# A change to a kernel

A Trainium2 kernel in raw Bass. Each change is traced through the code before it is run; then its result is given, and at the end why.

## The inputs

From the reference program:

~~~python
D_MODEL = 1024
BATCH = 1
SEQ = 128
DEPTH = 1
DEC_BATCH = 1
DEC_SEQ = 512
PAST_LEN = 128
GRID_W = 64
HG_HEADS = 4
HG_DK = 128
HG_DV = 128
HG_CHUNK = 64
DA_HEADS = 4
DA_DQK = 64
DA_DV = 2 * DA_DQK
Q_BLOCK = 128
N_EXPERTS = 16
EC_CAPACITY = 2
D_FF_EXPERT = 1024
ROPE_BASE = 10000.0
EPS = 1e-6
HG_W = HG_HEADS * HG_DK
HG_WV = HG_HEADS * HG_DV
DA_WQK = DA_HEADS * 2 * DA_DQK
DA_WV = DA_HEADS * DA_DV
SPLIT_SIZES = (HG_W, HG_W, HG_W, HG_WV, HG_WV, DA_WQK, DA_WQK, DA_WV, 2 * D_MODEL)
N_IN = sum(SPLIT_SIZES)
kernel_name = 'hybrid_hgrn2_diffattn_ec_moe_diffusion_step'
_drawn_inputs = setup_inputs
def setup_inputs(seed: int = 0) -> dict:
    key = jax.random.key(seed)
    ks = jax.random.split(key, 26)
    def nrm(k, shape, s):
        return jax.random.normal(k, shape, jnp.float32) * s
    D = D_MODEL
    return {
        'x_prompt': nrm(ks[0], (BATCH, SEQ, D), 1.0),
        'x_sample': nrm(ks[1], (DEC_BATCH, DEC_SEQ, D), 1.0),
        'cache_k': nrm(ks[2], (DEC_BATCH, DEPTH, PAST_LEN, DA_HEADS, 2, DA_DQK), 1.0),
        'cache_v': nrm(ks[3], (DEC_BATCH, DEPTH, PAST_LEN, DA_HEADS, DA_DV), 1.0),
        'state_hgrn': nrm(ks[4], (DEC_BATCH, DEPTH, 2, HG_HEADS, HG_DK, HG_DV), 0.5),
        'c': nrm(ks[5], (DEC_BATCH, D), 1.0),
        'c_ctx': nrm(ks[6], (D,), 1.0),
        'norm1_w': 1.0 + nrm(ks[7], (DEPTH, D), 0.02),
        'norm2_w': 1.0 + nrm(ks[8], (DEPTH, D), 0.02),
        'w_mod': nrm(ks[9], (DEPTH, D, 6 * D), 0.5 * D ** -0.5),
        'b_mod': nrm(ks[10], (DEPTH, 6 * D), 0.02),
        'w_in': nrm(ks[11], (DEPTH, D, N_IN), D ** -0.5),
        'b_gate': nrm(ks[12], (DEPTH, 2 * D), 0.02),
        'hgrn_lb_logits': nrm(ks[13], (2, DEPTH + 1, HG_W), 0.1),
        'hgrn_norm_w': 1.0 + nrm(ks[14], (DEPTH, HG_HEADS, HG_DV), 0.02),
        'qk_norm_w': 1.0 + nrm(ks[15], (DEPTH, 2, DA_DQK), 0.02),
        'diff_lambda': nrm(ks[16], (DEPTH, 4, DA_DQK), 0.1),
        'diff_subln_w': 1.0 + nrm(ks[17], (DEPTH, DA_DV), 0.02),
        'w_branch_hgrn': nrm(ks[18], (DEPTH, HG_WV, D), HG_WV ** -0.5),
        'w_branch_attn': nrm(ks[19], (DEPTH, DA_WV, D), DA_WV ** -0.5),
        'w_out': nrm(ks[20], (DEPTH, D, D), D ** -0.5),
        'router_w': nrm(ks[21], (DEPTH, D, N_EXPERTS), D ** -0.5),
        'w_exp_gate': nrm(ks[22], (DEPTH, N_EXPERTS, D, D_FF_EXPERT), D ** -0.5),
        'w_exp_up': nrm(ks[23], (DEPTH, N_EXPERTS, D, D_FF_EXPERT), D ** -0.5),
        'w_exp_down': nrm(ks[24], (DEPTH, N_EXPERTS, D_FF_EXPERT, D), D_FF_EXPERT ** -0.5),
    }
def setup_inputs(seed=0):
    import zlib
    import numpy as np
    out = dict(_drawn_inputs(seed))
    spreads = {}
    factors = {'cache_k': 3.467,
     'cache_v': 2.863,
     'state_hgrn': 8.0,
     'norm1_w': 3.01,
     'norm2_w': 8.0,
     'b_gate': 8.0,
     'hgrn_norm_w': 8.0,
     'qk_norm_w': 2.776,
     'diff_lambda': 7.664,
     'diff_subln_w': 25.076}
    for name, (base, spread) in spreads.items():
        noise = np.random.default_rng([zlib.crc32(name.encode()), seed]).standard_normal(out[name].shape)
        drawn = base * np.exp(spread * noise) if base else spread * noise
        out[name] = jnp.asarray(drawn.astype(out[name].dtype))
    for name, factor in factors.items():
        out[name] = (out[name] * factor).astype(out[name].dtype)
    return out
~~~

## The kernel

This version passes the check below. Parts that the changes do not touch are left out, as marked.

~~~python
from contextlib import ExitStack
import concourse.bass as bass
from concourse import mybir
F32 = mybir.dt.float32
F32R = mybir.dt.float32r
U32 = mybir.dt.uint32
U8 = mybir.dt.uint8
I32 = mybir.dt.int32
ALU = mybir.AluOpType
ACT = mybir.ActivationFunctionType
AX_X = mybir.AxisListType.X
P = 128
# ... lines 13 to 15 left out
T = NCTX + NLAT
NT = T // P
H = 4
# ... lines 19 to 28 left out
K_ID, K_MASK, K_RESET, K_SEL, K_COS, K_SIN = 0, 128, 128 + 14 * 64, 1664, 2048, 2304
# ... lines 30 to 32 left out
def fused_step(nc, A, outs):
# ... lines 34 to 39 left out
    with ExitStack() as ctx:
        def sem(name):
            return ctx.enter_context(nc.semaphore(name))
        N_ARENA = 30680
        arena = ctx.enter_context(nc.sbuf_tensor("arena", [P, N_ARENA], F32))[:, :]
        top = [0]
        def take(n):
            a = arena[:, top[0]:top[0] + n]
# ... lines 48 to 52 left out
        o_x = top[0]
# ... lines 54 to 57 left out
        sg = sg_flat.rearrange("p (h i n) -> p h i n", h=H, i=NT)
        oh = sg_flat.rearrange("p (h t) -> p h t", h=H)
        oa = take(2560).rearrange("p (h t) -> p h t", h=H)
        mg = arena[:, o_vso + 2560:o_vso + 7680].rearrange("p (c t) -> p c t", c=8)
        const = take(K_N - 14 * 64 + M8)
        o_st = top[0] - 512
# ... lines 64 to 72 left out
        reset = late(K_RESET, T)
# ... lines 74 to 95 left out
        modc = take(96).rearrange("p (q c) -> p q c", c=2)
# ... lines 97 to 100 left out
        ones = arena[:, top[0]:top[0] + P]
        ssq, rsq = take(80).rearrange("p (n e) -> p n e", e=8), take(80).rearrange("p (n e) -> p n e", e=8)
        negh = take(8)
        mx = take(2)
        nm, zz = [take(2) for _ in range(2)], [take(2) for _ in range(2)]
        rz = [take(2) for _ in range(3)]
        mix = take(1)
        sso, rso = take(1), take(1)
        ss5, rs5 = take(5), take(5)
        rmx, rzz, rrz = take(5), take(5), take(5)
        o_mrow = top[0]
        mrow = take(512)
        gst = [take(320) for _ in range(2)]
        state0 = arena[:, o_st:o_st + 1024].rearrange("p (d h e) -> p d h e", d=2, h=H)
        def part(base, n):
            return X[:, base:base + n]
        xnT = part(0, 5120).rearrange("p (k t) -> p k t", k=KD)
# ... lines 118 to 124 stand in the diff
        cv = part(8192, 512)
        ckT = part(8704, 512).rearrange("p (h t) -> p h t", h=H)
        pm = [[part(9216, 640), part(9856, 640)], [part(10496, 640), part(11904, 640)]]
        ATs = part(11136, 640)
        onb = part(11776, 128)
        lamv = part(7680, 256).rearrange("p (r e) -> p r e", r=4)
        lamp = part(7936, 128).rearrange("p (r e) -> p r e", r=2)
        sqq = part(9216, 512)
        qn = part(9728, 512)
        zr = part(10752, 512)
        QB = part(11264, 1280).rearrange("p (d t) -> p d t", d=2)
        sqo = part(8064, 128)
        Fb = part(0, 1280).rearrange("p (d t) -> p d t", d=2)
        Kb = part(1280, 1280).rearrange("p (d t) -> p d t", d=2)
        qh = part(2560, 640)
        bb = part(3200, 1280).rearrange("p (d t) -> p d t", d=2)
# ... lines 141 to 148 left out
        og = [Fb[:, 1, :]] * (H - 1) + [part(10624, 640)]
# ... lines 150 to 159 left out
        G1 = arena[:, o_vso:o_vso + 2048].rearrange("p (c n) -> p c n", c=2)
        m0 = o_vso + 2560
        vals = arena[:, m0 + 128:m0 + 208]
        idxf = arena[:, m0 + 208:m0 + 288]
        idxu = arena[:, m0 + 288:m0 + 368].bitcast(U32)
        gT = arena[:, m0 + 368:m0 + 384]
        iT = arena[:, m0 + 384:m0 + 400].bitcast(U32)
        gcur = arena[:, m0 + 400:m0 + 402]
        icur = arena[:, m0 + 402:m0 + 404].bitcast(U32)
        iscat = arena[:, m0 + 404:m0 + 405].bitcast(U32)
        iscatc = arena[:, m0 + 405:m0 + 406].bitcast(U32)
        iS = arena[:, m0 + 408:m0 + 424].bitcast(U32)
        iC = arena[:, m0 + 424:m0 + 440].bitcast(U32)
        A2f = arena[:, m0 + 512:m0 + 1152].rearrange("p (k t) -> p k t", k=KD)
        B2f = arena[:, m0 + 1152:m0 + 1792].rearrange("p (k t) -> p k t", k=KD)
        G2 = arena[:, m0 + 1792:m0 + 2816]
        xg = arena[:, m0 + 2816:m0 + 3840]
        aa = arena[:, m0 + 3840:m0 + 4864]
# ... lines 178 to 193 left out
        brow = arena[:, o_vso + 2048:o_vso + 2560]
        yq = [v_hg, arena[:, o_vso + 2560:o_vso + 5120].rearrange("p (i n) -> p i n", i=NT)]
# ... lines 196 to 204 left out
        def bank(b):
            return PS[:, 512 * b:512 * b + 512]
# ... lines 207 to 215 left out
        def use(key, pr, units=2, beside=0):
# ... lines 217 to 220 left out
        def piece(key, srcs, split=True):
# ... lines 222 to 227 left out
        def mod_piece(j, s):
            piece(("mod", j, s), [(0, 512, 4, rows(w_mod, 512 * j, 512, 4 * s, 4))], split=False)
        def mod_pieces(j):
            for s in range(2):
                mod_piece(j, s)
        ITER = [(h, i) for h in range(H) for i in range(NT)]
        NI = len(ITER)
        STEPS = []
        FIRST = (0, 2, 1, 3)
        piece(("mod", 0, 0), [(1024, 512, 2, rows(w_mod, 0, 512, 2, 2))], split=False)
        mod_piece(0, 1)
        for j in FIRST[1:]:
            mod_pieces(j)
            if j == 2:
                piece(("tok", 0, 0), [(0, 512, 4, rows(w_in, TOK[0], 512, 0, 4))])
        STEPS += [("mod", 0), ("xT", 0), ("hi", ("tok", 0, 0)), ("mod", 2), ("xT", 1), ("modc", 0), ("xT", 2), ("modc", 2),
                  ("lo", ("tok", 0, 0)),
                  ("mod", 1), ("xT", 3), ("xT", 4), ("hf", 0), ("mod", 3), ("modc", 1), ("modc", 3), ("hf", 1)]
        def gl_piece(c):
            piece(("gl", c), [(0, 256, 8, rows(w_in, C_GL + 256 * c, 256, 0, 8))])
        def head_pieces(h):
            piece(("f", h), [(0, 128, 8, rows(w_in, C_FF + 128 * h, 128, 0, 8)), (1024, 128, 8, rows(w_in, C_FB + 128 * h, 128, 0, 8))])
            piece(("q", h), [(0, 128, 8, rows(w_in, C_HQ + 128 * h, 128, 0, 8))])
        def br_piece(b, n):
            w = A[("w_branch_hgrn", "w_branch_attn")[b]][0]
            piece(("br", b, n), [(0, 512, 4, rows(w, 512 * n, 512, 0, 4))])
        def out_piece(n, s):
# ... lines 255 to 278 stand in the diff
        br_piece(1, 1)
        br_piece(0, 1)
        out_piece(0, 0)
        mod_piece(5, 0)
        out_piece(0, 1)
        mod_piece(5, 1)
        out_piece(1, 0)
        out_piece(1, 1)
        order = [k for k, _, sp in PIECES if sp]
        split(*order[1])
        for n in range(10):
            g, s = n // 2, n % 2
            split(*order[n + 2])
# ... lines 292 to 300 stand in the diff
            STEPS.append(("glv", k // 2, k % 2))
        at_da = {2: ("gl", 2), 4: ("gl", 3), 8: ("gl", 4), 12: ("f", 0), 16: ("q", 0), 19: ("gl", 5)}
        at_half = {n: n + 1 for n in range(-1, 19)} | {20: 20, 21: 21}
        for n in range(-1, NI + 2):
            STEPS.append(("da", n))
            if n - 1 in at_da:
                STEPS.append(("lo", at_da[n - 1]))
            if n in at_da:
                STEPS.append(("hi", at_da[n]))
            if n in at_half:
                half(at_half[n], 3)
                drain(at_half[n])
            if n == 19:
                STEPS.append(("pf", 0, 0, 0))
        def projections(h):
            return [("pf", h, 0, 0), ("pf", h, 0, 1), ("pf", h, 1, 0), ("pf", h, 1, 1), ("pq", h, 0), ("pq", h, 1)]
        STEPS += projections(0)[1:2] + [("f", 0, 0)] + projections(0)[2:4] + [("f", 0, 1)] + projections(0)[4:6]
        STEPS.append(("kb", 0))
        split("f", 1)
        STEPS += [("q", 0), ("qs", 0)]
        half(22, 2)
# ... lines 322 to 328 stand in the diff
            for lv in range(LEVELS):
                STEPS.append(("lev", h, lv))
                if (h, lv) in LEVEL_SPLITS:
                    split(*LEVEL_SPLITS[h, lv])
                if lv == 2 and h:
                    STEPS.append(("oTe", h - 1))
                if todo:
                    STEPS.append(todo.pop(0))
# ... lines 337 to 354 stand in the diff
                    drain(28 + lv // 2)
                if h == H - 1 and lv in (0, 2, 4):
# ... lines 357 to 364 stand in the diff
            STEPS.append(("prep2", h))
            if h + 1 < H:
# ... lines 367 to 374 stand in the diff
            if h + 1 < H:
                STEPS.append(("qs", h + 1))
                k = (25, 27, 28)[h]
                half(k, 3)
                drain(k)
            else:
                STEPS.append(("lo", ("br", 1, 0)))
                STEPS += [("ol", kt) for kt in range(4, 8)]
                STEPS.append(("hi", ("br", 0, 0)))
# ... lines 384 to 391 stand in the diff
        STEPS += [("ol", kt) for kt in range(4)]
        LATE = [4, 5, 10, 11]
        for c in range(8):
            if c >= 2:
                STEPS.append(("my", c))
            if c == 3:
                split("br", 0, 1)
            STEPS.append(("mrg", c))
            if c in (1, 4):
                split(*{1: ("br", 1, 1), 4: ("out", 0, 0)}[c])
            STEPS += [("sum", *p) for p in {0: [(4, 0), (4, 1)], 2: [(4, 2)], 3: [(4, 3)], 4: [(5, 0)], 5: [(5, 1)]}.get(c, ())]
        split("out", 0, 1)
        STEPS += [("sum", 5, 2), ("sum", 5, 3), ("modg", 4)]
        split("out", 1, 0)
        STEPS += [("out", 0, 0), ("out", 0, 1), ("modg", 5)]
# ... lines 407 to 417 left out
        for j in LATE[2:]:
            mod_pieces(j)
        STEPS += [("rt", 2), ("rt", 3), ("hT", 4), ("aff", 0), ("h2e", 4), ("mod", 10), ("rt", 4), ("g2", 10), ("aff", 1), ("eh",),
                  ("mod", 11), ("top",)]
        def modpair(j):
            return j // 2 if j < 4 else {5: 3, 6: 0, 7: 0, 8: 0, 9: 1, 10: 0, 11: 0}.get(j, 2)
        def colpair(j):
            return 2 if j == 9 else 3 if j in (6, 7, 8) else modpair(j)
        def opair(h):
            return 0 if h + 1 < H else 3
        def mrow_of(j):
            return mrow2 if j in (2, 3) else mrow
        for st in STEPS:
            k = st[0]
            if k == "mod":
                j = st[1]
                use(("modrow", j), modpair(j))
            elif k == "g2":
                use(("g2", 10), 1)
            elif k == "modg":
                j = st[1]
                use(("g1", j, 0), modpair(j), 1)
                use(("g1", j, 1), modpair(j), 1, 1)
            elif k == "modc":
                if st[1] == 9:
                    use(("modcol", 9), 2, 1, 1)
                else:
                    use(("modcol", st[1]), colpair(st[1]))
# ... lines 446 to 464 left out
            elif k == "diag":
# ... lines 466 to 476 left out
            elif k == "gl":
                pr = st[3]
                if pr == 3:
                    use(("gl", st[1], st[2]), pr)
                else:
                    use(("gl", st[1], st[2]), pr, 1, 1)
# ... lines 483 to 501 left out
        def begin(pe, key):
            if USE[key][1]:
                pe.wait_ge(free[USE[key][0]], USE[key][1])
        def wrote(ins, key):
            return ins.then_inc(full[USE[key][0]], USE[key][3])
# ... lines 507 to 514 left out
        s_sum, s_bias = sem("s_sum"), sem("s_bias")
# ... lines 516 to 541 left out
        s_icq, s_xgm, s_rt, s_ebl2, s_tbl = (sem(n) for n in ("s_icq", "s_xgm", "s_rt", "s_ebl2", "s_tbl"))
        s_er = [sem(f"s_er{s}") for s in range(NRE)]
        s_eh, s_el, s_eu = sem("s_eh"), sem("s_el"), sem("s_eu")
        s_icp, s_gath, s_xgT, s_xgf, s_xgh, s_xgl = (sem(n) for n in ("s_icp", "s_gath", "s_xgT", "s_xgf", "s_xgh", "s_xgl"))
        s_gt_e, s_up, s_dn, s_silu, s_a, s_aT, s_afc, s_ahi, s_alo, s_y, s_scat, s_gcp = (sem(n) for n in (
            "s_gt_e", "s_up", "s_dn", "s_silu", "s_a", "s_aT", "s_afc", "s_ahi", "s_alo", "s_y", "s_scat", "s_gcp"))
        rawfill = {}
        count = [0] * NRAW
        for n, (key, srcs, split) in enumerate(PIECES):
            count[n % NRAW] += 16 * len(srcs)
            rawfill[key] = count[n % NRAW]
        modno = {}
        for key, srcs, split in PIECES:
            if not split:
                modno[key] = len(modno) + 1
        used, nw, nr = {}, 0, 0
# ... lines 558 to 564 stand in the diff
                    used[key] = (s_rused, nr)
                else:
                    used[key] = (full[modpair(key[1])], USE[("modrow", key[1])][2])
            elif k in ("tok", "out"):
                if k == "out" and key[1] == 1:
                    used[key] = (full[0], USE["ot", NT - 1][2])
                elif key[2] == 0:
                    nw += 1
                    used[key] = (s_wused, nw)
                else:
                    used[key] = (full[2], USE[(k, key[1], 4)][2])
            elif k == "f":
                used[key] = (full[0], USE[("f", key[1], 1)][2])
            elif k == "q":
                used[key] = (full[1], USE[key][2])
            elif k == "gl":
                pr, _, made, _ = USE["gl", 2 * key[1] + 1, 1]
                used[key] = (full[pr], made)
            elif k == "br":
                c = 4 * key[2] + 3
                u = ("mx", "my")[key[1]], c
                used[key] = (full[USE[u][0]], USE[u][2])
# ... lines 587 to 594 left out
        for part in ("hi", "lo"):
            assert [st[1] for st in STEPS if st[0] in ("sp", part)] == SPLITS
        def gl_bank(c, b):
            pr = USE["gl", c, b][0]
# ... lines 599 to 610 left out
        def crossed(base, lv, mine):
            n, half = T * (2 << lv) // P, 64 >> lv
            off = o_x + base + (half if mine else 0)
            row = n - 1 if mine else n + 1
            a = arena[:, off:off + 2 * row * half].rearrange("p (d m b) -> p d m b", d=2, b=half)
# ... lines 616 to 618 left out
        def _(sp):
# ... lines 620 to 628 left out
            def load(n):
                key, srcs, split = PIECES[n]
                if n >= NRAW:
# ... lines 632 to 634 left out
                    else:
                        sp.wait_ge(*used[old])
                for off, cols, k, src in srcs:
                    dst = raw[n % NRAW][:, off:off + cols * k].rearrange("p (k n) -> p k n", k=k)
                    sp.dma_start(dst, src).then_inc(s_raw[n % NRAW], 16)
# ... lines 640 to 645 left out
            def load_small(dst, src, sig):
                sp.dma_start(dst, src).then_inc(sig, 16)
            load_small(*small[0], s_small)
            load_small(*small[1], s_small)
            sp.dma_start(raw[0][:, 0:1024].rearrange("p (k n) -> p k n", k=2), rows(w_mod, 0, 512, 0, 2)).then_inc(s_m0, 16)
            load(0)
            load(1)
            load_x(0)
            load(2)
            load_x(1)
            load_x(2)
            load(3)
            load_x(3)
            load(4)
            load_x(4)
            for n in range(5, 9):
                load(n)
            for dst, src in small[2:]:
                load_small(dst, src, s_late)
            STORES = {("gl", 3): range(0, 4), ("gl", 4): range(4, 8), ("f", 0): range(8, 12), ("q", 0): range(12, 16), ("gl", 5): range(16, 20),
                      ("mod", 6, 0): (20, 21), ("mod", 6, 1): (22, 23), ("mod", 7, 0): (24, 25, 26), ("gl", 7): (27,), ("mod", 4, 0): range(28, 32)}
            out_at = {"nk": RAWNO[("tok", 3, 1)], "nv": RAWNO[("tok", 4, 1)]}
            for n in range(9, len(PIECES) - 1):
                if n == out_at["nk"]:
                    sp.wait_ge(s_qr, 2 * NT)
                    sp.dma_start(new_k[0, 0].rearrange("t h m d -> t (h m d)"), kctx).then_inc(s_nk, 16)
                    for d in range(2):
                        sp.dma_start(state0[:, d], A["state_hgrn"][0, 0, d].rearrange("h k e -> k h e")).then_inc(s_st0, 16)
                if n == out_at["nv"]:
                    sp.wait_ge(free[USE[("tok", 2, 0)][0]], USE[("tok", 2, 0)][2])
                    sp.dma_start(new_v[0, 0].rearrange("t h d -> t (h d)"), vd[:, 0, :]).then_inc(s_nv, 16)
                if n == RAWNO[("mod", 4, 1)]:
                    filled(sp, ("o", H - 1))
                    load_brow(4)
                if n == RAWNO[("br", 1, 1)]:
                    for b in range(2):
                        sp.wait_ge(s_gst[b], 16 * 16)
                    for c in range(8):
                        sp.dma_start(gate[:, c::8, :], gl_raw[c::8].rearrange("j p t -> p j t")).then_inc(s_gin[c], 16)
                if n == RAWNO[("mod", 5, 1)]:
# ... lines 686 to 688 left out
                for k in STORES.get(PIECES[n][0], ()):
                    sp.wait_ge(free[USE["gl", k // 2, k % 2][0]], USE["gl", k // 2, k % 2][2])
# ... lines 691 to 705 left out
            def epiece(w, e, k, slot):
                src = w[bass.ds(e, 1), bass.ts(k, 2 * P), :].rearrange("a (k p) n -> p (a k) n", p=P)
                sp.dma_start(eraw[slot].rearrange("p (k n) -> p k n", k=2), src).then_inc(s_er[slot], 16)
# ... lines 709 to 711 left out
            for n in range(8):
                if n == NRE - NRAW:
# ... lines 714 to 716 left out
                    sp.wait_ge(*used[("mod", LATE[-1], 1)])
# ... lines 718 to 735 left out
            sp.wait_ge(s_st, 16 * H)
        @block.gpsimd
        def _(pool):
# ... lines 739 to 760 left out
            for h in range(H):
# ... lines 762 to 802 left out
        def _(act):
# ... lines 804 to 812 left out
            def hi(key):
                n, w = SPLITNO[key], width(key)
                landed(act, key)
                if n >= NHL:
                    act.wait_ge(*used[SPLITS[n - NHL]])
                a.activation(hl(key)[0][:, 0:w], rawv(key)[:, 0:w], ACT.Copy).then_inc(s_hi, 1)
            def evac(dst, key, func=ACT.Copy, src=None, **kw):
                filled(act, key)
                release(a.activation(dst, src, func, **kw), key)
# ... lines 822 to 833 left out
                a.activation(EWh[n % NEW], eraw[n % NRE], ACT.Copy).then_inc(s_eh, 1)
            for n, st in enumerate(STEPS):
                k = st[0]
                if k in ("sp", "hi"):
                    hi(st[1])
                elif k == "mod":
                    j = st[1]
                    if j not in (6, 7, 8):
                        evac(mrow_of(j)[0:2, :], ("modrow", j), src=bank(2 * modpair(j))[0:2, :])
                    if j == 0:
                        square_x(1)
                        square_x(2)
                        square_x(3)
                    if j == 2:
                        square_x(4)
                elif k == "g2":
                    act.wait_ge(s_mgl, 8)
                    evac(G2s[0:CAP, 0:512], ("g2", 10), src=bank(2)[0:CAP, :])
                elif k == "modr":
                    j = st[1]
                    evac(mrow[0:2, :], ("modrow", j), src=bank(2 * modpair(j))[0:2, :])
                elif k == "modg":
                    j = st[1]
                    for c in range(2):
                        evac(G1[:, c, 512 * (j - 4):512 * (j - 3)], ("g1", j, c), src=bank(2 * modpair(j) + c))
                elif k == "hf":
                    for kt in range(4 * st[1], 4 * st[1] + 4):
                        act.wait_ge(s_hf, kt + 1)
                        a.activation(act_hi[:, kt, :], xnT[:, kt, :], ACT.Copy).then_inc(s_hh, 1)
                elif k == "tok" and st[2] == 1:
                    g = st[1]
                    for i in range(NT):
                        key = ("tok", g, i)
                        if g < 2:
                            filled(act, key)
                            if g or i:
                                act.wait_ge(s_rdq, 5 * g + i)
                            a.activation(sqq, bank(i), ACT.Square).then_inc(s_sqq, 1)
                        elif g == 2:
                            evac(vd[:, i, :], key, src=bank(i))
                        elif g == 3:
                            evac(v_hg[:, i, :], key, src=bank(i))
                        else:
                            if i == 0:
                                act.wait_ge(s_nk, 16)
                            evac(sg[:, :, i, :], key, ACT.Silu, src=bank(i).rearrange("p (h n) -> p h n", h=H))
                elif k == "qkT":
                    act.wait_ge(s_hl, KD)
                    for i in range(NT):
                        dst = (qT, kT)[st[1]][:, :, P * i:P * i + P]
                        evac(dst, ("qkT", st[1], i), src=bank(6 + i % 2).rearrange("p (h t) -> p h t", h=H))
                elif k == "da":
# ... lines 886 to 899 left out
                    if 0 <= n < NI:
# ... lines 901 to 903 left out
                        evac(ATs[:, 0:nk], ("AT", n), src=pair(2)[:, 0:nk])
# ... lines 905 to 908 left out
                elif k == "f":
                    h, d = st[1], st[2]
                    if h and d == 0:
                        act.wait_ge(s_scan, h)
                        filled(act, ("diag", h - 1))
                    evac(halves(Fb[:, d, :]), st, ACT.Sigmoid, src=as2(pair(1 - d)))
# ... lines 915 to 922 left out
                elif k == "qs":
# ... lines 924 to 926 left out
                    evac(halves(qh), ("q", h), ACT.Silu, src=as2(pair(1)))
# ... lines 928 to 939 left out
                elif k == "states":
                    h = st[1]
                    for d in range(2):
                        evac(kTs[:, d, 0:512], ("kT", h, d), src=bank(6 + d))
                elif k == "sqr":
                    h = st[1]
                    if h + 1 < H:
# ... lines 947 to 949 left out
                elif k == "oTe":
                    h = st[1]
                    evac(oh[:, h, :], ("oT", h), src=pair(opair(h))[:, 0:T], scale=hnw[:, h:h + 1])
                elif k == "glv":
# ... lines 954 to 956 left out
                    filled(act, ("gl", c, b))
                    release(a.activation(gst[b], gl_bank(c, b)[:, 0:320], ACT.Identity, bias=bgate[:, c:c + 1]), ("gl", c, b))
                elif k == "ol":
                    kt = st[1]
                    if kt == 4:
                        filled(act, ("gl", 15, 1))
# ... lines 963 to 981 left out
                elif k == "aff":
# ... lines 983 to 985 left out
                    if g == 0:
                        act.wait_ge(s_work, 1)
                        evac(work[0:NE, :], ("affT", 0), src=bank(2)[0:NE, :])
                elif k == "h2e":
# ... lines 990 to 992 left out
                    for kt in range(KD):
                        ins = a.activation(h2[q % 2][:, kt, :], pair(USE["hT", q][0])[:, P * kt:P * kt + P], ACT.Identity,
                                           scale=A2[:, kt, 0:1], bias=modc[:, 24 + kt, 0:1])
# ... lines 996 to 1026 left out
            evac(G2s[0:CAP, 512:1024], ("g2", 11), src=bank(5)[0:CAP, :])
# ... lines 1028 to 1044 left out
        def _(dve):
# ... lines 1046 to 1052 left out
            def own(sig):
                count[sig.name] = count.get(sig.name, 0) + 1
# ... lines 1055 to 1125 left out
            def middle(lv):
                n, half = T * (2 << lv) // P, 64 >> lv
                off = o_x + B_BB + half - 1
                a = arena[:, off:off + 2 * (T + 1)].rearrange("p (d m) -> p d m", d=2)[:, :, 0:T:2 * half]
# ... lines 1130 to 1137 left out
            def place(h, lv):
# ... lines 1139 to 1141 left out
                src = pair(2 + lv % 2)[:, 0:T].rearrange("p (c t) -> p c t", c=NT)
                release(v.copy_predicated(attn.rearrange("p (c t) -> p c t", c=NT), msk, src), key)
                read(key)
            def diagonal(h):
                key = ("diag", h)
# ... lines 1147 to 1150 left out
            def weighted(j, part):
                s, k0 = part // 2, 2 * (part % 2)
                if part == 0 and j == 4:
                    filled(dve, ("o", H - 1))
                    link(v.memset(ones, 1.0))
                if part == 0 and j == 5:
                    for b in range(2):
                        dve.wait_ge(s_gst[b], 16 * 16)
                landed(dve, ("mod", j, s))
                w = rawv(("mod", j, s)).rearrange("p (k n) -> p k n", k=4)
                for kk in (k0, k0 + 1):
                    kt = 4 * s + kk
                    for c in range(2):
                        out, by = wsum[j][:, c, :], cond[:, kt, c:c + 1]
                        if kt == 0:
                            ins = v.tensor_scalar(out, w[:, kk, :], by, None, ALU.mult)
                        else:
                            ins = v.scalar_tensor_tensor(out=out, in0=w[:, kk, :], scalar=by, in1=out, op0=ALU.mult, op1=ALU.add)
                        if kk == 3 and c == 1:
                            ins.then_inc(s_sum, 1)
# ... lines 1171 to 1177 stand in the diff
                        if c == 0:
                            link(ins)
                    ins.then_inc(s_bias, 1)
                    own(s_bias)
            def residual(key, src, i, n_, nh):
                filled(dve, key)
                y = yt[n_ % 2]
                release(v.tensor_tensor(y, src, G1[:, min(i, 1), 512 * nh:512 * nh + 512], ALU.mult), key)
                read(key)
                xx = x1[:, i, 512 * nh:512 * nh + 512]
                v.tensor_tensor(xx, xx, y, ALU.add).then_inc(s_x1, 1)
                own(s_x1)
            def modulate_2(q):
                c = min(LAST[q], 1)
                key = ("hT", q)
# ... lines 1193 to 1199 left out
                v.tensor_tensor(h2_, h2_, modc[:, 24:32, c:c + 1].broadcast_to([P, KD, P]), ALU.add).then_inc(s_h2, 1)
# ... lines 1201 to 1221 left out
                link(v.tensor_tensor(lamp, v4[:, :, 0, :], v4[:, :, 1, :], ALU.mult))
                v.tensor_reduce(lam[:, 0:2], lamp, AX_X, ALU.add).then_inc(s_lame, 1)
                own(s_lame)
            def modulate(kt):
                for c, tok in ((1, slice(P, T)), (0, slice(0, P))):
                    ins = v.tensor_scalar(xnT[:, kt, tok], xnT[:, kt, tok], A1[:, kt, c:c + 1], modc[:, kt, c:c + 1], ALU.mult, ALU.add)
                    if c:
                        link(ins)
                ins.then_inc(s_hf, 1)
                own(s_hf)
            def lo_x(kt):
                dve.wait_ge(s_hh, kt + 1)
                v.tensor_tensor(act_lo[:, kt, :], xnT[:, kt, :], act_hi[:, kt, :].bitcast(F32), ALU.subtract).then_inc(s_hl, 1)
                own(s_hl)
            for n, st in enumerate(STEPS):
# ... lines 1237 to 1243 stand in the diff
                    release(v.tensor_tensor(modc[:, 4 * j:4 * j + 4, :], src, bcol[:, 4 * j:4 * j + 4].unsqueeze(2).broadcast_to([P, 4, 2]),
                                            ALU.add), ("modcol", j))
                    read(("modcol", j))
                    if j in (2, 3):
# ... lines 1248 to 1254 stand in the diff
                    weighted(st[1], st[2])
                elif k == "xT":
                    i = st[1]
                    key = ("xT", i)
                    filled(dve, key)
                    release(v.tensor_copy(xnT[:, :, P * i:P * i + P], pair(USE[key][0]).rearrange("p (k t) -> p k t", k=KD)), key)
                    read(key)
                    if i == 0:
                        norm_x(1)
                        norm_x(2)
                    if i == 1:
                        norm_x(3)
                    if i == 2:
                        norm_x(4)
                elif k == "hf":
# ... lines 1270 to 1312 left out
                elif k == "q":
                    h = st[1]
                    dve.wait_ge(s_ln, h + 1)
                    link(v.tensor_tensor_scan(bb[:, 0, :], reset, Fb[:, 0, :], 0.0, ALU.mult, ALU.add))
                    v.tensor_tensor_scan(bb[:, 1, ::-1], reset, Fb[:, 1, ::-1], 0.0, ALU.mult, ALU.add).then_inc(s_scan, 1)
                    own(s_scan)
                elif k == "pre":
# ... lines 1320 to 1399 left out
                elif k == "mrg":
                    c = st[1]
                    if c == 0:
                        dve.wait_ge(s_st, 16 * H)
# ... lines 1404 to 1422 left out
                elif k == "out" and st[2] == 1:
                    dve.wait_ge(s_x1in, 16 * (NT + 1))
                    dve.wait_ge(free[modpair(4)], USE[("g1", 4, 1)][2])
                    for i in range(NT):
                        residual(("out", 0, i), bank(i), i, i, 0)
                elif k == "ot" and st[2] == 1:
                    q = st[1]
                    if q == 0:
                        v.memset(work[0:CTXR.stop, :], -1.0).then_inc(s_work, 1)
                        own(s_work)
                        dve.wait_ge(free[modpair(5)], USE[("g1", 5, 1)][2])
# ... lines 1434 to 1460 left out
                elif k == "top":
# ... lines 1462 to 1482 left out
                    for dst, src in ((A2f, A2), (B2f, modc[:, 24:32, :])):
                        link(v.tensor_copy(dst[:, :, 0:CAP_LAT], src[:, :, 1:2].broadcast_to([P, KD, CAP_LAT])))
                        link(v.tensor_copy(dst[:, :, CAP_LAT:CAP], src[:, :, 0:1].broadcast_to([P, KD, CAP_CTX])))
# ... lines 1486 to 1555 left out
        def _(pe):
# ... lines 1557 to 1565 left out
            def turn_row(j):
                begin(pe, ("modcol", j))
                pe.wait_ge(free[modpair(j)], USE[("modrow", j)][2])
                for q in range(4):
                    ins = t.transpose(bank(2 * colpair(j) + 1)[:, 2 * q:2 * q + 2], mrow_of(j)[0:2, P * q:P * q + P], ident[0:2, 0:2])
                wrote(ins, ("modcol", j))
            def turn_tokens(i):
                pe.wait_ge(s_xn, i + 1)
                begin(pe, ("xT", i))
                for q in range(KD):
                    ins = t.transpose(pair(USE[("xT", i)][0])[:, P * q:P * q + P], xt[i % 4][:, P * q:P * q + P], ident)
                wrote(ins, ("xT", i))
            def rows_group(kind, g, s):
# ... lines 1579 to 1581 left out
                for i in range(NT):
                    if s == 0:
                        begin(pe, (kind, g, i))
# ... lines 1585 to 1592 left out
                    if s == 1:
                        wrote(ins, (kind, g, i))
# ... lines 1595 to 1610 left out
            def scores(n):
                h, i = ITER[n]
                for m in range(2):
                    r = slice(64 * m, 64 * m + 64)
                    begin(pe, ("s", n, m))
# ... lines 1616 to 1621 left out
                    wrote(ins, ("s", n, m))
            def branch_gate(j, out, bias):
                begin(pe, ("g2", j))
                t.matmul(out, sel[0:2, 2, :], mrow[0:2, :], start=True, stop=False)
                wrote(t.matmul(out, sel[0:1, 0, :], bias[0:1, :], start=False, stop=True), ("g2", j))
            pe.wait_ge(s_small, 32)
            for n, st in enumerate(STEPS):
                k = st[0]
                if k == "mod":
# ... lines 1631 to 1633 left out
                    begin(pe, ("modrow", j))
                    for s in range(2):
                        if j == 0 and s == 0:
                            pe.wait_ge(s_m0, 16)
                        else:
                            landed(pe, ("mod", j, s))
                        w = rawv(("mod", j, s)).rearrange("p (k n) -> p k n", k=4)
                        for kk in range(4):
                            kt = 4 * s + kk
                            if j == 0 and kt == 2:
                                landed(pe, ("mod", 0, 0))
                            ins = t.matmul(bank(2 * modpair(j))[0:2, :], cond[:, kt, :], w[:, kk, :], start=kt == 0, stop=kt == 7)
                        if s == 0:
                            ins.then_inc(s_rused, 1)
                        if j == 1 and s == 0:
                            turn_tokens(3)
                            turn_tokens(4)
                    wrote(ins, ("modrow", j))
                elif k == "g2":
                    pe.wait_ge(free[0], USE["modrow", 10][2])
                    pe.wait_ge(s_brow, 48)
                    branch_gate(10, bank(2), brow)
                elif k == "modg":
                    j = st[1]
                    pe.wait_ge(s_bias, j - 3)
# ... lines 1659 to 1672 stand in the diff
                elif k == "xT":
                    if st[1] < 3:
                        turn_tokens(st[1])
                elif k in ("tok", "out"):
                    rows_group(*st)
                elif k == "qkT":
                    g = st[1]
                    for i in range(NT):
                        pe.wait_ge(s_qr, 5 * g + i + 1)
                        begin(pe, ("qkT", g, i))
                        for h in range(H):
                            ins = t.transpose(bank(6 + i % 2)[:, P * h:P * h + P], yq[g][:, i, P * h:P * h + P], ident)
                        wrote(ins, ("qkT", g, i))
                elif k == "da":
                    n_ = st[1]
                    if n_ == -1:
# ... lines 1689 to 1705 left out
                    if 0 <= n_ < NI:
                        nt = NT if ITER[n_][1] else 1
                        pe.wait_ge(s_A, n_ + 1)
                        begin(pe, ("AT", n_))
# ... lines 1710 to 1714 left out
                    if 0 <= n_ < NI:
                        wrote(ins, ("AT", n_))
                    elif n_ >= NI:
                        ins.then_inc(s_oaT, 1)
                elif k == "pf":
# ... lines 1720 to 1722 left out
                    if b == 0:
                        begin(pe, ("f", h, d))
                    ins = column_half(1 - d, b, wh, wl, 0, 8)
                    if b == 1:
                        wrote(ins, ("f", h, d))
                elif k == "pq":
# ... lines 1729 to 1731 left out
                    if b == 0:
                        begin(pe, ("q", h))
                    ins = column_half(1, b, wh, wl, 0, 8)
                    if b == 1:
                        wrote(ins, ("q", h))
                elif k == "diag":
                    h = st[1]
                    pe.wait_ge(s_ksum, h + 1)
                    begin(pe, st)
# ... lines 1741 to 1743 left out
                    wrote(ins, st)
                elif k == "lev":
                    h, lv = st[1], st[2]
                    pe.wait_ge(s_qk, LEVELS * h + lv + 1)
                    begin(pe, st)
# ... lines 1749 to 1751 left out
                    wrote(ins, st)
                elif k == "states":
                    h = st[1]
                    pe.wait_ge(s_ksb, h + 1)
                    for d in range(2):
                        begin(pe, ("kT", h, d))
                        for s, c in enumerate(OF_DIR[d]):
                            ins = t.transpose(bank(6 + d)[:, P * s:P * s + P], E[0][:, d, P * c:P * c + P], ident)
                        wrote(ins, ("kT", h, d))
                    hs = slice(P * h, P * h + P)
                    for d in range(2):
                        begin(pe, ("U", h, d))
# ... lines 1764 to 1766 left out
                        wrote(ins, ("U", h, d))
                elif k == "o":
                    h = st[1]
                    hs = slice(P * h, P * h + P)
                    begin(pe, ("o", h))
# ... lines 1772 to 1781 left out
                    wrote(ins, ("o", h))
                elif k == "oT":
                    h = st[1]
                    pe.wait_ge(s_og, h + 1)
                    begin(pe, ("oT", h))
                    for c in range(NT):
                        ins = t.transpose(pair(opair(h))[:, P * c:P * c + P], og[h][:, P * c:P * c + P], ident)
                    wrote(ins, ("oT", h))
                elif k == "gl":
# ... lines 1791 to 1793 left out
                    key = ("gl", c // 2)
                    pe.wait_ge(s_lo, SPLITNO[key] + 1)
                    wh, wl = (w[:, :, P * (c % 2):P * (c % 2) + P] for w in both(key, 8))
                    begin(pe, ("gl", c, b))
# ... lines 1798 to 1800 left out
                    wrote(ins, ("gl", c, b))
                elif k in ("my", "mrg"):
# ... lines 1803 to 1809 left out
                    begin(pe, u)
                    wrote(columns(USE[u][0], wh, wl, 4 * b, 4, u == ("mx", 0)), u)
                elif k == "ot":
# ... lines 1813 to 1816 left out
                    if part_ == 0:
                        begin(pe, ("ot", q))
# ... lines 1819 to 1822 left out
                    if part_ == 1:
                        wrote(ins, ("ot", q))
                elif k == "hT":
                    q_ = st[1]
                    pe.wait_ge(s_xn2, q_ + 1)
                    begin(pe, st)
                    for q in range(KD):
                        ins = t.transpose(pair(USE[st][0])[:, P * q:P * q + P], xn2[q_ % 2][:, P * q:P * q + P], ident)
                    wrote(ins, st)
                elif k == "rt":
                    q = st[1]
                    g = q // 4
                    if q in (0, 4):
                        begin(pe, ("logits", g))
# ... lines 1837 to 1843 left out
                    if q >= 3:
                        wrote(ins, ("logits", g))
                    else:
                        ins.then_inc(s_rt, 1)
                elif k == "aff":
                    g = st[1]
                    pe.wait_ge(s_aff, g + 1)
                    begin(pe, ("affT", g))
                    for n_, j in enumerate(range(GROUP[g].start, GROUP[g].stop)):
                        ins = t.transpose(bank(2 + g)[0:NE, P * n_:P * n_ + P], aff[:, j, :], ident)
                    wrote(ins, ("affT", g))
                elif k == "top":
                    pe.wait_ge(s_gi, 1)
                    begin(pe, ("gi",))
# ... lines 1858 to 1861 left out
                    wrote(t.transpose(bank(7)[0:CAP_CTX, NE:2 * NE], vals[CTXR, CTXC], idc), ("gi",))
# ... lines 1863 to 1909 left out
            pe.wait_ge(free[0], USE["modrow", 11][2])
# ... lines 1911 to 1936 left out
    for lv in range(LEVELS):
# ... lines 1938 to 1967 left out
def kernel(**inputs):
# ... lines 1969 to 1979 left out
    laid = {"const": tables(), "cols": columns_of(x),
            "ckT": _np.ascontiguousarray(x["cache_k"].reshape(NPAST, H, 2 * DQK).transpose(2, 1, 0).reshape(P, H * NPAST))}
# ... lines 1982 to 1990 left out
    return tuple(r.results[0][f"out_{i}_dram"] for i in range(len(_OUTS)))
~~~

## The check

Each version is built for the chip and then run in the instruction-level simulator with its race detector on. The run must end, and the outputs must be finite and agree with the reference within bounds. A version can fail by a data race, a semaphore race, a deadlock, NaN or inf, wrong values, a read of memory that it has not written, or a refusal by the build. The simulator fills memory that was never written with NaN and refuses most reads of bytes that still belong to an earlier tile.

## Change 1, to the kernel above

~~~diff
--- before.py
+++ after.py
@@ -118,7 +118,9 @@
         xt = [part(b, 1024) for b in (5120, 6144, 9216, 10240)]
         sq1 = part(11264, 1024)
         mrow2 = arena[:, o_vso:o_vso + 512]
-        wsum = {j: arena[:, o:o + 1024].rearrange("p (c n) -> p c n", c=2) for j, o in ((4, o_st), (5, o_mrow), (9, o_x + 11264))}
+        wsum = {j: arena[:, o:o + 1024].rearrange("p (c n) -> p c n", c=2)
+                for j, o in ((6, o_x + 11264), (7, o_x + 10240), (8, o_x + 11264), (9, o_x + 10240), (4, o_st), (5, o_mrow))}
+        SUMMED = tuple(wsum)
         qT = part(0, 2560).rearrange("p (h t) -> p h t", h=H)
         kT = part(2560, 2560).rearrange("p (h t) -> p h t", h=H)
         vd = part(5120, 2560).rearrange("p (i n) -> p i n", i=NT)
@@ -255,24 +257,24 @@
             piece(("out", n, s), [(0, 512, 4, rows(A["w_out"][0], 512 * n, 512, 4 * s, 4))])
         def split(*key):
             STEPS.append(("sp", key))
+        SUM_AT = {4: [(6, 0)], 5: [(6, 1)], 6: [(7, 0), (7, 1)], 7: [(8, 0)], 8: [(8, 1), (9, 0)], 9: [(9, 1)]}
         for g in range(5):
             for s in range(2):
                 if (g, s) != (0, 0):
                     piece(("tok", g, s), [(0, 512, 4, rows(w_in, TOK[g], 512, 4 * s, 4))])
-                if g == 4:
-                    mod_piece(9, s)
+                for p in SUM_AT.get(2 * g + s - 2, ()):
+                    mod_piece(*p)
         for c in range(5):
             gl_piece(c)
+            for p in SUM_AT.get(c + 8, ()):
+                mod_piece(*p)
         head_pieces(0)
         gl_piece(5)
         head_pieces(1)
-        mod_pieces(6)
         gl_piece(6)
         head_pieces(2)
-        mod_pieces(7)
         head_pieces(3)
         gl_piece(7)
-        mod_pieces(8)
         br_piece(1, 0)
         br_piece(0, 0)
         mod_pieces(4)
@@ -292,9 +294,11 @@
             STEPS.append(("tok", g, s))
             if s == 0 and g in (1, 2):
                 STEPS.append(("qkT", g - 1))
+            for j, s in SUM_AT.get(n, ()):
+                STEPS += [("sum", j, 2 * s), ("sum", j, 2 * s + 1)]
             if n in (6, 7):
-                STEPS += [("sum", 9, 2 * (n - 6)), ("sum", 9, 2 * (n - 6) + 1)]
-        STEPS.append(("modc", 9))
+                STEPS.append(("modc", n))
+        STEPS += [("modc", 8), ("modc", 9)]
         def half(k, pr):
             STEPS.append(("gl", k // 2, k % 2, pr))
         def drain(k):
@@ -322,7 +326,7 @@
         half(23, 2)
         drain(22)
         drain(23)
-        STEPS += [("mod", 6), ("pre", 0), ("diag", 0)]
+        STEPS += [("pre", 0), ("diag", 0)]
         LEVEL_SPLITS = {(0, 2): ("q", 1), (0, 4): ("gl", 6), (0, 6): ("f", 2), (1, 2): ("q", 2), (2, 0): ("f", 3), (2, 2): ("q", 3), (2, 4): ("gl", 7)}
         for h in range(H):
             todo = projections(h + 1) if h + 1 < H else []
@@ -337,18 +341,10 @@
                 if h + 1 < H and lv in (3, 5):
                     STEPS.append(("f", h + 1, lv // 2 - 1))
                 if lv == 0:
-                    if h == 0:
-                        STEPS.append(("modr", 6))
                     if h == 1:
                         drain(26)
-                    if h == 0:
-                        STEPS.append(("modc", 6))
-                    if h >= 2:
-                        STEPS.append(("modv", 5 + h))
                     if h:
                         STEPS.append(("sqr", h - 1))
-                if lv == 1 and h == 0:
-                    STEPS.append(("modv", 6))
                 if lv == 1 and h:
                     STEPS += [("sqg", h - 1), ("oT", h - 1)]
                 if h == H - 1 and lv in (2, 4, 6):
@@ -357,8 +353,6 @@
                     half(29 + lv // 2, 1)
             if h == 0:
                 half(24, 0)
-            elif h + 1 < H:
-                STEPS.append(("mod", 6 + h))
             STEPS.append(("prep", h))
             if h + 1 < H:
                 STEPS.append(("kb", h + 1))
@@ -367,8 +361,6 @@
                 STEPS.append(("q", h + 1))
                 if h == 0:
                     drain(24)
-                else:
-                    STEPS.append(("modr", 6 + h))
             else:
                 STEPS.append(("hi", ("br", 1, 0)))
             STEPS.append(("states", h))
@@ -384,8 +376,6 @@
             STEPS.append(("o", h))
             if h + 1 < H:
                 STEPS += [("pre", h + 1), ("diag", h + 1)]
-                if h:
-                    STEPS.append(("modc", 6 + h))
             if h == 0:
                 half(26, 3)
         STEPS += [("sqr", H - 1), ("my", 0), ("sqg", H - 1), ("oT", H - 1), ("lo", ("br", 0, 0)), ("my", 1), ("oTe", H - 1)]
@@ -558,7 +548,7 @@
         for key, _, _ in PIECES:
             k = key[0]
             if k == "mod" and key[1] in wsum:
-                used[key] = (s_sum, 2 * (9, 4, 5).index(key[1]) + key[2] + 1)
+                used[key] = (s_sum, 2 * SUMMED.index(key[1]) + key[2] + 1)
             elif k == "mod":
                 if key[2] == 0:
                     nr += 1
@@ -1171,7 +1161,7 @@
                             own(s_sum)
                         else:
                             link(ins)
-                if part == 3 and j < 9:
+                if part == 3 and j < 6:
                     dve.wait_ge(s_brow, 16 * (j - 3))
                     for c in range(2):
                         ins = v.tensor_tensor(wsum[j][0:1, c, :], wsum[j][0:1, c, :], brow[0:1, :], ALU.add)
@@ -1237,7 +1227,7 @@
                 k = st[0]
                 if k in ("sp", "lo"):
                     lo(st[1])
-                elif k == "modv" or k == "modc" and st[1] not in (6, 7, 8):
+                elif k == "modc":
                     j = st[1]
                     filled(dve, ("modcol", j))
                     src = bank(2 * colpair(j) + 1)[:, 0:8].rearrange("p (q c) -> p q c", c=2)
@@ -1248,7 +1238,7 @@
                         k0 = 4 * (j - 2)
                         link(v.scalar_tensor_tensor(out=A1[:, k0:k0 + 4, :], in0=modc[:, 8 + k0:12 + k0, :], scalar=1.0,
                                                     in1=n1c[:, k0:k0 + 4].unsqueeze(2).broadcast_to([P, 4, 2]), op0=ALU.add, op1=ALU.mult))
-                    if j == 8:
+                    if j == 9:
                         link(v.scalar_tensor_tensor(out=A2, in0=modc[:, 32:40, :], scalar=1.0,
                                                     in1=n2c.unsqueeze(2).broadcast_to([P, 8, 2]), op0=ALU.add, op1=ALU.mult))
                 elif k == "sum":
@@ -1659,14 +1649,16 @@
                     for w_ in range(2):
                         begin(pe, ("g1", j, w_))
                         wrote(t.matmul(bank(2 * modpair(j) + w_), ones, wsum[j][:, w_, :], start=True, stop=True), ("g1", j, w_))
-                elif k == "modc" and st[1] == 9:
+                elif k == "modc" and st[1] >= 6:
+                    j = st[1]
                     pe.wait_ge(s_late, 80)
-                    begin(pe, ("modcol", 9))
-                    pe.wait_ge(*used[("mod", 9, 1)])
+                    begin(pe, ("modcol", j))
+                    pe.wait_ge(*used[("mod", j, 1)])
                     for q in range(4):
                         for c in range(2):
-                            ins = t.matmul(bank(5)[:, 2 * q + c:2 * q + c + 1], wsum[9][:, c, P * q:P * q + P], reset[:, 1:2], start=True, stop=True)
-                    wrote(ins, ("modcol", 9))
+                            out = bank(2 * colpair(j) + 1)[:, 2 * q + c:2 * q + c + 1]
+                            ins = t.matmul(out, wsum[j][:, c, P * q:P * q + P], reset[:, 1:2], start=True, stop=True)
+                    wrote(ins, ("modcol", j))
                 elif k == "modc":
                     if st[1] != 3:
                         turn_row(st[1])
~~~

### Trace

**1. The diff, hunk by hunk.**
- `wsum` grows to keys 6, 7, 8, 9, 4, 5: 6 and 8 at X+11264, 7 and 9 at X+10240, 1024 columns each. `SUMMED` holds that order.
- `SUM_AT` moves the pieces for `mod` 6 to 9 in `PIECES` to sit among the `tok` and first `gl` pieces. The later `mod_pieces(6)`, `(7)` and `(8)` go.
- `STEPS` gains `sum` steps at n = 4 to 9, `modc` 6 and 7 at n = 6 and 7, and `modc` 8 and 9 after them.
- The `mod`, `modr`, `modv` and `modc` steps for 6 to 8 leave the head loop.
- `used` takes its `s_sum` value from `SUMMED`.
- The `brow` addition is limited to `j < 6`.
- The DVE `modc` branch serves every j, and A2 is formed at `j == 9`.
- PE forms the columns for j >= 6 by matmuls of `wsum[j]` with `reset[:, 1:2]`, into bank `2 * colpair(j) + 1` (7 for j = 6 to 8, 5 for j = 9).

**2. `s_sum` counting.** `ins.then_inc(s_sum, 1)` fires at `kk == 3 and c == 1`, so once per (j, s). The order of `sum` steps is (6,0), (6,1), (7,0), (7,1), (8,0), (8,1), (9,0), (9,1), then 4 and 5, giving values 1 to 8, then 9 to 12. `2 * SUMMED.index(j) + s + 1` gives (6,1) = 2, (7,1) = 4, (8,1) = 6, (9,1) = 8, (4,0) = 9. They agree.

**3. Does `wsum[8]` overwrite `wsum[6]` while PE reads it?** DVE starts `sum 8` at n = 7. At n = 6 it passed `filled(dve, ("modcol", 6))`, which PE signals on the last of its eight matmuls. The Trainium skill's tensor engine page says matmuls complete in program order, so every read is over. `wsum[9]` over `wsum[7]` has the same cover: `modc 7` at n = 7, first write at n = 8.

**4. Other tenants of X+10240..12288.** `zr` (10752..11264) lies under `wsum[7]`. The lines that use `zr` are left out, so who reads it last is not shown. `qn` ends at 10240 and `sqq` before it, so neither overlaps. `sq1` and `xt[3]` belong to the norm phase, and `QB` and `pm` to later ones.

**5. PSUM and operands.** `use(("modcol", j), colpair(j))` claims all of pair 3 for 6 to 8, in `STEPS` order, and `begin` waits for `free`. The earlier `qkT` tiles in banks 6 and 7 are thus drained first. The new matmuls read fp32 from SBUF and write one fp32 column in one bank, each with `start=True`; their columns do not accumulate onto each other, so clearing neighbouring bits costs nothing. `reset` is covered by `pe.wait_ge(s_late, 80)`.

**6. A2 and modc.** A2 needs modc columns 32:40, the outputs of j = 8 and 9. `modc 8` stands directly before `modc 9` in `STEPS`, and `read` follows each release. The values are complete when `j == 9`.

**7. Does anything depend on where the moved pieces stood in `PIECES`?** The indices run: `mod` (0,0), (0,1) at 0 and 1, `mod 2` at 2 and 3, `tok` (0,0) at 4, `mod 1` at 5 and 6, `mod 3` at 7 and 8. Then `tok` (0,1) is 9, (1,0) 10, (1,1) 11, (2,0) 12, (2,1) 13 and (3,0) 14. For g = 3, s = 0, `SUM_AT.get(4)` adds `("mod", 6, 0)` at 15. Then `tok` (3,1) is 16, `("mod", 6, 1)` 17, `tok` (4,0) 18, `("mod", 7, 0)` 19, `("mod", 7, 1)` 20, `tok` (4,1) 21, `("mod", 8, 0)` 22, and `("gl", 0)` 23. `("gl", 5)` comes later still, after `head_pieces(0)`.

The sync loop keys its stores by those names. No hunk touches `STORES`, which holds `("mod", 6, 0): (20, 21), ("mod", 6, 1): (22, 23), ("mod", 7, 0): (24, 25, 26)`. The loop `for n in range(9, len(PIECES) - 1)` runs `for k in STORES.get(PIECES[n][0], ())` and then `sp.wait_ge(free[USE["gl", k // 2, k % 2][0]], USE["gl", k // 2, k % 2][2])`.

**8. The wait at n = 15.** For k = 20 it waits until gate half `("gl", 10, 0)` has been evacuated. That key arises from `half(20, 3)`, placed after `("da", 20)`. Its PE code waits `pe.wait_ge(s_lo, SPLITNO[key] + 1)` with `key = ("gl", 10 // 2) = ("gl", 5)`, so piece `("gl", 5)` must have landed and been split.

The same sync queue issues that piece, well after index 15. In the old order `gl_piece(5)` and `head_pieces(1)` preceded `mod_pieces(6)`, so the wait could be met.

**9. Can the count be met some other way?** `USE[...][2]` is a cumulative count on `free[3]`, and `at_half` places half 20 after twenty earlier halves on pair 3. Those also need `gl` pieces 0 to 4, at indices 23 and beyond, none of them issued. Whether the load at 15 stands before or after this wait is in omitted lines, but index 16, `tok` (3,1), is issued only on a later trip of the loop. PE therefore stops at the second half of `tok` 3, waiting for a split of a piece that never arrives, and the `da` steps are never reached. The waits form a cycle: SP on the release of gl 10, that release on PE's gl step, and that step on a load from SP.

**10. Other removed steps.** With `mod` 6 to 8 gone from PE, `nr` counts j = 0, 2, 1, 3, 10, 11, matching the `s_rused` increments from the remaining `mod` steps. The split order is unchanged, since all moved pieces have `split=False`. `s_bias` still comes only from j = 4 and 5.

**11. Weighing.** The arithmetic, the buffer reuse and the PSUM claims hold in the printed lines; the omitted `zr` lines leave one open point. The store schedule is still keyed to piece names that moved ahead of the work they wait for. That block is certain on every schedule and comes at the fifteenth piece, before the sums for j = 7 can get their data. The forecast is a deadlock on the sync queue.

Verdict before the run: it deadlocks (chance of passing: 3 in 100).

### Result

The version deadlocked.

~~~text
DeadlockException: Deadlock detected!
simulate(): machine quiescent with 47 timeline(s) still parked — deadlock:
  core 0 I-2131: parked on SemWait { wait: SyncWait { sync_type: semaphore, id: 113, ant_name: Some("s_hi"), wait_mode: sem_ge_imm, wait_value: Some(8), wait_reg: None }, receive_overhead_ns: 7 }
  core 0 I-4490: parked on SemWait { wait: SyncWait { sync_type: semaphore, id: 104, ant_name: Some("psum_free0"), wait_mode: sem_ge_imm, wait_value: Some(14), wait_reg: None }, receive_overhead_ns: 29 }
[cut]
~~~

## Trying a fix

Steps 7 to 9 found it: `s_hi` parked at 8 is the split of `tok` (3,1), piece 16, behind the store wait at 15; the log is cut. The store keys need pieces after their halves' inputs. Moving `mod` 8 and 9 before `gl` 0 keeps slot reuse acyclic too.

~~~diff
--- before.py
+++ after.py
@@ -265,8 +265,8 @@
                 for p in SUM_AT.get(2 * g + s - 2, ()):
                     mod_piece(*p)
+        for p in SUM_AT[8] + SUM_AT[9]:
+            mod_piece(*p)
         for c in range(5):
             gl_piece(c)
-            for p in SUM_AT.get(c + 8, ()):
-                mod_piece(*p)
         head_pieces(0)
         gl_piece(5)
@@ -654,5 +654,5 @@
                 load_small(dst, src, s_late)
             STORES = {("gl", 3): range(0, 4), ("gl", 4): range(4, 8), ("f", 0): range(8, 12), ("q", 0): range(12, 16), ("gl", 5): range(16, 20),
-                      ("mod", 6, 0): (20, 21), ("mod", 6, 1): (22, 23), ("mod", 7, 0): (24, 25, 26), ("gl", 7): (27,), ("mod", 4, 0): range(28, 32)}
+                      ("gl", 6): range(20, 24), ("f", 3): (24, 25, 26), ("gl", 7): (27,), ("mod", 4, 0): range(28, 32)}
             out_at = {"nk": RAWNO[("tok", 3, 1)], "nv": RAWNO[("tok", 4, 1)]}
             for n in range(9, len(PIECES) - 1):
~~~

Halves 20 to 23 need pieces up to `("f", 1)`, all issued before `("gl", 6)`; halves 24 to 26 need `("gl", 6)` and `("f", 2)`, issued before `("f", 3)`. With the `gl` run contiguous, no load of `mod` 6 to 9 waits for a `gl` slot that is freed only after `modc` 9. The value of `NRAW`, the left-out uses of `zr` and the other buffer tenants remain the risk, so a second fault may show. A pass is more likely than not. Chance of passing: 66 in 100.

The patched version deadlocked.

~~~text
DeadlockException: Deadlock detected!
simulate(): machine quiescent with 44 timeline(s) still parked — deadlock:
  core 0 I-122: parked on SemWait { wait: SyncWait { sync_type: semaphore, id: 127, ant_name: Some("s_sum"), wait_mode: sem_ge_imm, wait_value: Some(6), wait_reg: None }, receive_overhead_ns: 0 }
  core 0 I-2215: parked on SemWait { wait: SyncWait { sync_type: semaphore, id: 113, ant_name: Some("s_hi"), wait_mode: sem_ge_imm, wait_value: Some(11), wait_reg: None }, receive_overhead_ns: 7 }
  core 0 I-2217: parked on DeviceAcquire { device: Engine { engine: DVE, component: WAIT_STAGE }, role: OTHER, parts: DeviceParts { mask: 65535, mode: 0 } }
  core 0 I-2219: parked on DeviceAcquire { device: Engine { engine: DVE, component: WAIT_STAGE }, role: OTHER, parts: DeviceParts { mask: 65535, mode: 0 } }
[cut]
~~~

### A second try, on top of the first

The store cycle is gone: the log, again cut, shows the first patch's reordering as the new fault. `s_hi` at 11 is the split of `("gl", 0)`, the eleventh split. `s_sum` at 6 marks `("mod", 8, 1)` used; that is likely the sync queue's slot wait, which puts `NRAW` at 3, as `("gl", 0)` moved from index 23 to 26 and `("mod", 8, 1)` to 23. At n = 8 `split` stands before `sum` (8,1), so the load waits for the sum and the sum for the split. The fear behind the move was unfounded if, as is likely, a split piece's raw slot is freed by its split. The repair has to load `("gl", 0)` before `("mod", 8, 1)`, as change 1 did, so its piece order returns; the moved store keys stay.

~~~diff
--- before.py
+++ after.py
@@ -265,8 +265,8 @@
                 for p in SUM_AT.get(2 * g + s - 2, ()):
                     mod_piece(*p)
-        for p in SUM_AT[8] + SUM_AT[9]:
-            mod_piece(*p)
         for c in range(5):
             gl_piece(c)
+            for p in SUM_AT.get(c + 8, ()):
+                mod_piece(*p)
         head_pieces(0)
         gl_piece(5)
~~~

With three slots, `("gl", 0)` follows `("mod", 7, 1)`, summed at n = 6; `("gl", 1)` follows `("gl", 0)`, split at n = 8; `("mod", 9, 1)` follows `("mod", 8, 1)`. Each is free before the new piece is needed. Stores 20 to 26 still wait only for issued pieces. The left-out slot wait and the other tenants of the `wsum` ranges, `zr` among them, could still hide a race, which is less likely than a pass. Chance of passing: 77 in 100.

The patched version passed the check.

The run confirms the store cure and that the first try's reordering caused the second deadlock; it was not run on a chip. Change 1 stays whole, and only the `STORES` keys differ. The first try's "keeps slot reuse acyclic too" is false: that order closed a cycle. The second try's "has to load `("gl", 0)` before `("mod", 8, 1)`" is too strict: if there are three slots, it is enough that `("gl", 0)` does not reuse a slot whose release comes after its own split, and the steps could have been reordered instead. `NRAW` at 3 and the slot freed by a split are guesses at left-out lines that the runs fit but do not prove. The waits for the releases of halves 20 to 23 now stand at the turn of `("gl", 6)` in the SP loop; whether its own load comes before or after them is in left-out lines.

## Why change 1 failed

A queue must not wait for work that needs a load it issues later. The rule comes from the code: SP issues its loads and store waits in one order. Before the change `gl_piece(5)` and `head_pieces(1)` preceded `mod_pieces(6)`, as did the `gl` and head pieces before them, and that order made the waits keyed to it safe.

The first try showed a second rule: where pieces share raw slots, the order of the loads must also fit the order in which `STEPS` frees those slots. Change 1's own order keeps to it. With all of `mod` 8 and 9 in front of `gl` 0 it was broken: the load of `("gl", 0)` then likely waited for the slot of `("mod", 8, 1)`, and at n = 8 DVE takes the split of `("gl", 0)` before the sum of `("mod", 8, 1)`.

A chip would hang too (not run), since the Trainium skill's page on debugging hangs lists an unsatisfiable set of semaphore waits as a cause of hangs.

The trace in hindsight. The forecast was right, by the real cause. Steps 7 and 8 decided it: the index of `("mod", 6, 0)` against the stale `STORES` key.

Step 9, "PE therefore stops at the second half of `tok` 3", is false: ACT halts at the split of `("tok", 3, 1)`, queued before `("tok", 2, 1)`, so group 2 is not evacuated and PE stops earlier, likely at `begin` for the first half of group 3.

Step 11, "comes at the fifteenth piece", is false: index 15 is the sixteenth piece.

Step 1, "leave the head loop", is false in a detail: the `("mod", 6)` step stood just before that loop, in `STEPS += [("mod", 6), ("pre", 0), ("diag", 0)]`. Nothing in the forecast rests on it.

Step 4 left `zr` under `wsum[7]` open on omitted lines. The patched version keeps that overlap and passes, so the doubt is settled for the simulator. Step 9 left the load's place relative to the wait open; the stall follows either way.

To carry over. When loads are reordered on a queue, look up every table keyed by a load's name and check that each wait hung on a moved load, and each wait for a buffer slot that it reuses, needs only loads that the queue issues earlier.
